# A change to a kernel

A Trainium2 kernel in Tile. Each change is traced through the code before it is run; then its result is given, and at the end why.

## The inputs

From the reference program:

~~~python
D_MODEL = 1024
BATCH = 1
SEQ = 256
DEPTH = 1
D_MIX = D_MODEL
D_CONV = D_MIX // 2
CONV_GROUPS = 8
D_GLA = D_MIX - D_CONV
GLA_HEADS = 4
HEAD_V = D_GLA // GLA_HEADS
HEAD_K = HEAD_V // 2
D_GLA_K = GLA_HEADS * HEAD_K
GATE_RANK = 16
GATE_NORMALIZER = 16.0
CHUNK = 64
D_FF = 2816
CONV_WIDTH = 3
EPS = 1e-6
SPLIT_SIZES = (D_CONV, D_CONV, D_CONV,
               D_GLA_K, D_GLA_K, D_GLA, D_GLA,
               GATE_RANK, GATE_RANK)
D_IN = sum(SPLIT_SIZES)
QBLK = 128
P_DIM = 256
MLA_HEADS = 8
Q_LORA = 256
KV_LORA = 128
NOPE_D = 64
ROPE_D = 32
V_D = 64
ROPE_THETA = 10000.0
ML_HEADS = 4
ML_HD = 128
ML_W = ML_HEADS * ML_HD
CONV_K = 4
MIX_W = MLA_HEADS * V_D + ML_W
IN_W = Q_LORA + KV_LORA + ROPE_D + ML_W + ML_W + ML_HEADS + ML_HEADS
N_GROUPS = 4
EXPERTS_PER_GROUP = 8
N_EXPERTS = N_GROUPS * EXPERTS_PER_GROUP
TOP_K = 2
D_EXPERT = 256
MOE_BLK = 128
_drawn_inputs = setup_inputs
def setup_inputs(seed=0):
    out = dict(first_inputs(seed))
    for name, value in second_inputs(seed + 1).items():
        if name != "x":
            out[name + "_2"] = value
    return out
def setup_inputs(seed=0):
    import zlib
    import numpy as np
    out = dict(_drawn_inputs(seed))
    spreads = {}
    factors = {'gate_bias_fwd': 2.871,
     'gate_bias_bwd': 2.804,
     'q_norm_g_2': 8.0,
     'kv_norm_g_2': 7.984,
     'conv_b_2': 3.882,
     'b_igate_2': 64.0,
     'mh_norm_g_2': 13.791,
     'ml_skip_2': 24.863,
     'b_router_group_2': 64.0,
     'b_router_expert_2': 42.057,
     'norm_ple_g_2': 64.0,
     'norm_ffn_g_2': 6.189}
    for name, (base, spread) in spreads.items():
        noise = np.random.default_rng([zlib.crc32(name.encode()), seed]).standard_normal(out[name].shape)
        drawn = base * np.exp(spread * noise) if base else spread * noise
        out[name] = jnp.asarray(drawn.astype(out[name].dtype))
    for name, factor in factors.items():
        out[name] = (out[name] * factor).astype(out[name].dtype)
    return out
~~~

## The kernel

This version passes the check below. Parts that the changes do not touch are left out, as marked.

~~~python
import collections
import itertools
import math
from contextlib import ExitStack
import numpy as np
import concourse.bass as bass
import concourse.tile as tile
from concourse import mybir
FT = mybir.dt.float32
FR = mybir.dt.float32r
BF = mybir.dt.bfloat16
I32 = mybir.dt.int32
U32 = mybir.dt.uint32
AF = mybir.ActivationFunctionType
OP = mybir.AluOpType
AX = mybir.AxisListType
PSUM = bass.MemoryType.PSUM
T = 256
D = 1024
KT = 8
FF = 22
EPS = 1e-6
QUADS = (0, 4, 6, 8, 10, 12, 14)
IN_QUADS = ((0, 4), (8, 24))
BUSY = 3
# ... lines 26 to 32 stand in the diff
    for name, n in (("g_mix", 8), ("g_ffn", 8), ("conv_a", 12),
                    ("gate_bias", 4), ("head_norm", 1), ("g_mix2", 8), ("g_q", 2),
                    ("g_kv", 1), ("conv_w", 16), ("conv_b", 4), ("mh_norm", 4), ("ml_skip", 4),
                    ("g_moe", 8), ("g_ple", 8), ("gate_if", 2), ("rope", 4)):
        COLS[name] = (at, n)
        at += n
    return at
NCOL = _col_layout()
WARM = 10
class Act:
# ... lines 43 to 60 left out
    def activation(self, out, in_, func, **kw):
# ... lines 62 to 65 left out
        if name:
            if self.load is not None:
                self.order(i.ins, self.load)
            self.users.append(i.ins)
        return i
class Kern:
    def __init__(self, ctx, tc, I, out):
        self.ctx, self.tc, self.I, self.out = ctx, tc, I, out
        self.keep = None
        self.nc = tc.nc
        self.V, self.A, self.PE, self.SP, self.G = self.nc.vector, Act(tc), self.nc.tensor, self.nc.sync, self.nc.gpsimd
    def col(self, name, i=0, rows=slice(None)):
        at, n = COLS[name]
        return self.cols[rows, at + i:at + i + 1]
    def split(self, hl, src, scale=None, eng=None):
        h, l = hl if isinstance(hl, tuple) else (hl[:, 0], hl[:, 1])
        if scale is None:
            a = self.A.activation(h, src, AF.Copy)
            v = (eng or self.V).tensor_tensor(l, src, h.bitcast(FT), op=OP.subtract)
        else:
            a = self.A.activation(h, src, AF.Copy, scale=scale)
            v = self.V.scalar_tensor_tensor(l, src, scale, h.bitcast(FT), op0=OP.mult, op1=OP.subtract)
        return a, v
    def two(self, name, shape):
        return [self.lp.tile(shape, FR, name=name, tag=f"hlA{i}") for i in range(2)]
# ... lines 91 to 94 left out
    def mm(self, ps, lhsT, rhs, first=True, last=True):
        return self.kept(self.PE.matmul(ps, lhsT, rhs, start=first, stop=last, skip_group_check=True))
    def warm(self, n, ps=None):
        ps = ps or self.bank()
        for _ in range(n):
            self.mm(ps, self.onb, self.onb[:, None].to_broadcast([128, 4, 128]))
        return ps
    def kept(self, i):
# ... lines 103 to 112 left out
    def bank(self, name="mm"):
        return self.pp.tile([128, 512], FT, name=name, tag="mm", bufs=4)
    def stream_init(self, raw, hl):
        self.raw_bufs, self.hl_bufs = raw, hl
        self.pages, self.where = [], []
        self.n_load = self.n_prep = self.n_take = 0
        self.raw_t, self.hl_t, self.raw_loads = {}, {}, []
        for _ in range(3):
            self.G.memset(self.wring.tile([128, 2, 1024], FR, name="hl", tag="hl", bufs=hl)[0:1, 0, 0:1].bitcast(FT), 0.0)
    def stream_add(self, dram, n_units):
        for u in range(n_units):
            if u % 2 == 0:
                self.pages.append((dram[u // 2], min(2, n_units - u)))
            self.where.append((len(self.pages) - 1, u % 2))
    def _load(self):
        j = self.n_load
        if j < len(self.pages):
            src, n = self.pages[j]
            t = self.raws.tile([128, 2048], FT, name="raw", tag="raw", bufs=self.raw_bufs)
            if j:
                self.raw_loads.append(self.SP.dma_start(t[:, 0:n * 1024], src[:, 0:n * 1024]))
# ... lines 134 to 137 left out
    def _prep(self, eng=None):
# ... lines 139 to 142 left out
        if u < self.n_first and u % 5 == 4:
            hl = self.b1.tile([128, 2, 1024], FR, name="hx", tag="hx")
        else:
            hl = self.wring.tile([128, 2, 1024], FR, name="hl", tag="hl", bufs=self.hl_bufs)
        for a in (0, 512) if u == 0 else (0,):
            b = 512 if u == 0 else 1024
            self.prepared = self.split(hl[:, :, a:a + b], self.raw_t[pg][:, i * 1024 + a:i * 1024 + a + b], eng=eng)
        self.hl_t[u] = hl
        self.n_prep += 1
        if i == self.pages[pg][1] - 1:
            del self.raw_t[pg]
            while self.n_load < min(len(self.pages), pg + 1 + self.raw_bufs):
                self._load()
    def take(self):
# ... lines 157 to 160 left out
        return self.hl_t.pop(u)
    def pump(self, after=(), most=4, eng=None, ahead=None):
        ahead = ahead or (4 if self.n_take < self.n_first - 5 else 3)
        for _ in range(min(most, self.n_take + ahead - self.n_prep, len(self.where) - self.n_prep)):
            self._prep(eng)
            self.keep_after(self.prepared, after)
# ... lines 167 to 169 left out
    def strips(self, extra=None, bank=None):
        bank = bank or self.bank
        ps = [bank(), bank()]
        for j in range(4):
            w = self.take().rearrange("p a (k n) -> p a k n", k=2)
            for k in range(2):
# ... lines 176 to 181 left out
                for i, (wh, x) in enumerate(passes):
                    for s in range(4):
                        self.last_mm = self.mm(ps[s // 2][:, (s % 2) * T:(s % 2 + 1) * T],
                                               w[:, wh, k, s * 128:(s + 1) * 128], x[:, kt],
                                               kt + i == 0 and s % 2 == 0, kt + i == KT + 1)
# ... lines 187 to 197 left out
    def run(self):
        tc, ctx = self.tc, self.ctx
        self.const = ctx.enter_context(tc.tile_pool(name="const", bufs=1))
        self.pp = ctx.enter_context(tc.tile_pool(name="psum", bufs=1, space=PSUM))
# ... lines 202 to 211 left out
        self.lp = ctx.enter_context(tc.tile_pool(name="long", bufs=1, reuse_waits="tile"))
# ... lines 213 to 215 left out
        with tc.tile_pool(name="b1", bufs=1) as self.b1:
# ... lines 217 to 221 left out
    def consts(self, done):
        V, G, c = self.V, self.G, self.const
# ... lines 224 to 226 left out
        G.iota(jp, pattern=[[1, 128]], base=0, channel_multiplier=-1)
        self.ident = c.tile([128, 128], FT, name="ident")
        v(V.tensor_scalar(self.ident, jp, 0, None, op0=OP.is_equal))
        self.ident1 = self.bm.tile([128, 128], FT, name="ident1")
        v(V.tensor_scalar(self.ident1, self.ident, 1.0, None, op0=OP.add))
        self.upper = self.bm.tile([128, 128], I32, name="upper")
        v(V.tensor_scalar(self.upper, jp, 0, None, op0=OP.is_gt))
        self.upb = c.tile([128, 128], BF, name="upb")
        v(V.tensor_scalar(self.upb, jp, 0, None, op0=OP.is_gt))
        G.memset(self.onesh, 1.0 / 128)
    def mixer(self, bm_cm):
        V, A, G, PE, SP = self.V, self.A, self.G, self.PE, self.SP
        I, b1, c, bm = self.I, self.b1, self.const, self.bm
        mm, mm3, col = self.mm, self.mm3, self.col
# ... lines 241 to 268 left out
        xHL = self.two("xHL", [128, KT, T])
# ... lines 270 to 272 left out
        for kt in range(KT):
# ... lines 274 to 280 left out
        for kt in range(0, KT, 2):
# ... lines 282 to 302 left out
        V.scalar_tensor_tensor(q, pq, 0.125, rb_b2, op0=OP.mult, op1=OP.mult)
        V.tensor_tensor(k, pk, rb_b2, op=OP.mult)
        self.consts(V.tensor_tensor(rb2, rb, rb, op=OP.mult))
# ... lines 306 to 364 left out
        ps = [[self.acc() for r in range(2)] for d in range(2)]
        at = bm.tile([128, 2, 2, 2, 128], FT, name="at")
# ... lines 367 to 416 left out
        V.tensor_tensor(gcr, pc, rb2_b2, op=OP.mult)
        V.tensor_tensor(u0, pv_, gcr, op=OP.mult)
# ... lines 419 to 445 left out
        V.tensor_tensor(gcr, pc, rb2_b2, op=OP.mult)
        pv_, pb = self.strips()
        V.tensor_tensor(u1, pv_, gcr, op=OP.mult)
# ... lines 449 to 453 left out
        for n, kt in enumerate(order[:6]):
            self.rows_product(acc, [self.take()], [yHL[kt // 4][:, :, kt % 4]], n == 0, False)
            self.pump()
        hls = [self.take(), self.take()]
        self.pump(most=1)
        self.rows_product(acc, hls, [yHL[kt // 4][:, :, kt % 4] for kt in order[6:]], False, True)
        xHL = self.two("xHL2", [128, KT, T])
# ... lines 461 to 467 left out
    def boundary(self, acc, g_row, g_next, xHL, fill):
        V, A, b1, col, x = self.V, self.A, self.b1, self.col, self.x
        y = b1.tile([128, 4, 512], FT, name="y", tag="w8")
        ss = b1.tile([128, 4], FT, name="ss", tag="ss")
        r = b1.tile([128, 2], FT, name="rp", tag="rp", bufs=2)
        before = {}
        def seq(eng, i):
            if eng in before:
                A.order(i.ins, before[eng].ins)
            before[eng] = i
            return i
        half = [slice(0, 512), slice(512, 1024)]
        def factor(t):
            for n in range(2):
                i = 2 * t + n
                seq("A", A.activation(y[:, i], acc[t][n], AF.Square, accum_out=ss[:, i:i + 1]))
            s, rt = ss[:, 2 * t:2 * t + 1], r[:, t:t + 1]
            seq("V", V.tensor_tensor(s, s, ss[:, 2 * t + 1:2 * t + 2], op=OP.add))
            seq("A", A.activation(rt, s, AF.Ln, bias=self.epsc[:, 0:1], scale=1.0 / D))
            seq("A", A.activation(rt, rt, AF.Exp, scale=-0.5))
        def added(t, n):
            i = 2 * t + n
            seq("V", V.scalar_tensor_tensor(y[:, i], acc[t][n], r[:, t:t + 1], g_row[:, half[n]], op0=OP.mult, op1=OP.mult))
            seq("V", V.tensor_tensor(x[:, t, half[n]], y[:, i], x[:, t, half[n]], op=OP.add))
        banks = {}
        def transposed(t, kts):
            for kt in kts:
                if kt // 2 not in banks:
                    banks[kt // 2] = self.acc("xt")
                at = (kt % 2) * T + t * 128
                self.PE.transpose(banks[kt // 2][:, at:at + 128], x[:, t, kt * 128:(kt + 1) * 128], self.ident)
        def of(kt):
            return banks[kt // 2][:, (kt % 2) * T:(kt % 2 + 1) * T]
        def high(kt):
            return seq("A", A.activation(xHL[0][:, kt], of(kt), AF.Copy, scale=col(g_next, kt)))
        def low(kt):
            return seq("V", V.scalar_tensor_tensor(xHL[1][:, kt], of(kt), col(g_next, kt), xHL[0][:, kt].bitcast(FT),
                                                   op0=OP.mult, op1=OP.subtract))
# ... lines 506 to 516 left out
        for kt in range(4):
            high(kt)
        seq("A", next(fill))
        for kt in range(4):
# ... lines 521 to 523 left out
        for kt in range(4, KT):
# ... lines 525 to 540 left out
        ps = self.bank()
        before = self.last_mm
# ... lines 543 to 554 left out
    def feed_forward(self):
        V, A, b1, tc = self.V, self.A, self.b1, self.tc
# ... lines 557 to 566 left out
        for n in range(NG + 1):
# ... lines 568 to 589 left out
            if n:
                a = aHL.pop(n - 1)
                if n == NG:
                    hls = [self.take(), self.take()]
# ... lines 594 to 606 left out
        xHL = self.two("x2HL", [128, KT, T])
# ... lines 608 to 612 left out
    def consts2(self, ff, done):
        V, A, G, SP, c, b2c, I, col = self.V, self.A, self.G, self.SP, self.const, self.b2c, self.I, self.col
# ... lines 615 to 622 left out
        at = COLS["g_moe"][0]
# ... lines 624 to 627 left out
        cs = self.cs = b2c.tile([128, T], FT, name="cs")
# ... lines 629 to 634 left out
        V.tensor_scalar(kk[r], kk[r], 12582912.0, None, op0=OP.add)
# ... lines 636 to 676 left out
    def block2(self):
        tc = self.tc
        V, A, G, PE, SP = self.V, self.A, self.G, self.PE, self.SP
        mm, mm3, col = self.mm, self.mm3, self.col
# ... lines 681 to 686 left out
        r3, cs = self.r3, self.cs
# ... lines 688 to 706 left out
        V.tensor_tensor(fz[g], pmi[g, 0], r3[g], op=OP.mult)
# ... lines 708 to 716 left out
        def compressed():
            pss = self.bank()
# ... lines 719 to 745 left out
        for b, ps in enumerate(self.strips(lambda kt: compressed() if kt == 4 else None, bank=self.acc)):
# ... lines 747 to 755 left out
        for b, ps in enumerate(pz):
# ... lines 757 to 855 left out
        def ml_scores(h):
# ... lines 857 to 862 left out
            if not ams:
                late.append(b2.tile([128, 4, 384], FT, name="late", tag="qT"))
# ... lines 865 to 931 left out
        list(ml_out(0))
# ... lines 933 to 940 left out
        hls = []
        def part(t, n, kts, c0=0, c1=512):
            ts, ns = slice(t * 128, (t + 1) * 128), slice(n * 512 + c0, n * 512 + c1)
            for kt in kts:
                mm3(acc[t][n][:, c0:c1], yH[:, kt, ts], yL[:, kt, ts], hls[kt][:, 0, ns], hls[kt][:, 1, ns], kt == 0,
                    kt == KT - 1)
        for kt in range(4):
            hls.append(self.take())
            for t in range(2):
                for n in range(2):
                    part(t, n, (kt,))
# ... lines 952 to 967 left out
        hls += [self.take() for _ in range(4)]
# ... lines 969 to 972 left out
        for kts in ((4, 5), (6, 7)):
            for n in range(2):
                part(0, n, kts)
# ... lines 976 to 979 left out
        part(1, 0, (4,))
        part(1, 1, (4,))
        part(1, 0, (5, 6))
        for n in range(2):
            self.x3_columns(0, n)
        part(1, 0, (7,))
        self.x3_rows(1, 0)
        self.x3_squares(1, 0, self.x3T[:, 1])
        part(1, 1, (5,))
        self.x3_logits(0, range(KT))
        self.x3_columns(1, 0)
        part(1, 1, (6, 7))
        pts = [self.bank(), self.bank()]
        seq = self.seq
# ... lines 994 to 997 left out
        for k in (0, 2):
            seq(V, self.x3_rows(1, 1, k * 128, k * 128 + 256))
            seq(A, A.activation(self.x3T[:, 0, k:k + 2].rearrange("p k m -> p (k m)"), self.x3[:, 1, 512 + k * 128:768 + k * 128],
                                AF.Square, accum_out=self.ss[:, 3 + k // 2:4 + k // 2]))
# ... lines 1002 to 1004 left out
        seq(V, V.tensor_tensor(self.ss[:, 3:4], self.ss[:, 3:4], self.ss[:, 4:5], op=OP.add))
# ... lines 1006 to 1008 left out
        self.x3_logits(1, range(4, KT))
# ... lines 1010 to 1012 left out
    def seq(self, e, i, n=None):
        for j in [i] if n is None else itertools.islice(i, n):
            if e in self.seqs:
                self.A.order(j.ins, self.seqs[e].ins)
            self.seqs[e] = j
    def x3_init(self, ps):
        self.x3_ps = ps
        self.x3 = self.x
        self.x3T = self.raws.tile([128, 2, KT, 128], FT, name="x3T", tag="raw", bufs=self.raw_bufs)
        self.ss = self.lp.tile([128, 5], FT, name="ss")
# ... lines 1023 to 1026 left out
        self.A.order(self.G.iota(p, pattern=[[0, 1]], base=0, channel_multiplier=1,
                                 allow_small_or_imprecise_dtypes=True).ins, self.summed.ins)
        self.V.tensor_scalar(q, p, 32.0, None, op0=OP.is_ge)
        for edge in (64.0, 96.0):
            self.V.scalar_tensor_tensor(q, p, edge, q, op0=OP.is_ge, op1=OP.add)
        self.V.scalar_tensor_tensor(q, q, 224.0, p, op0=OP.mult, op1=OP.add)
        self.V.tensor_scalar(r, p, 64.0, 192.0, op0=OP.is_ge, op1=OP.mult)
        self.V.tensor_tensor(r, r, p, op=OP.add)
        self.own = {True: q, False: r}
        self.pw = self.lp.tile([128, 32], FT, name="pw")
        for e in range(8):
            self.A.order(self.G.memset(self.pw[:, e::8], 0.5 ** e).ins, self.folded.ins)
    def x3_rows(self, t, n, c0=0, c1=512):
        at = self.x3[:, t, n * 512 + c0:n * 512 + c1]
        return self.V.tensor_tensor(at, self.x3_ps[t][n][:, c0:c1], at, op=OP.add)
    def x3_squares(self, t, n, junk):
        return self.A.activation(junk[:, 4 * n:4 * n + 4].rearrange("p k m -> p (k m)"),
                                 self.x3[:, t, n * 512:(n + 1) * 512], AF.Square, accum_out=self.ss[:, 2 * t + n:2 * t + n + 1])
    def x3_factor(self, t):
        s1, r = self.ss[:, 2 * t:2 * t + 1], self.r4[:, t:t + 1]
        i = [self.V.tensor_tensor(s1, s1, self.ss[:, 2 * t + 1:2 * t + 2], op=OP.add),
             self.A.activation(r, s1, AF.Ln, bias=self.epsc[:, 0:1], scale=1.0 / D),
# ... lines 1049 to 1052 left out
    def x3_columns(self, t, n, k0=0, k1=4, pt=None, vector=False):
        pt = pt or self.bank()
        for k in range(k0, k1):
            kt = 4 * n + k
            self.kept(self.PE.transpose(pt[:, k * 128:(k + 1) * 128], self.x3[:, t, kt * 128:(kt + 1) * 128], self.ident))
        dst, src = self.x3T[:, t, 4 * n + k0:4 * n + k1], pt[:, k0 * 128:k1 * 128].rearrange("p (k m) -> p k m", k=k1 - k0)
        return self.V.tensor_copy(dst, src) if vector else self.A.activation(dst, src, AF.Copy)
    def x3_logits(self, t, kts):
        if t not in self.logits:
            self.logits[t] = self.bank()
        for kt in kts:
            self.mm(self.logits[t][:, 0:36], self.x3T[:, t, kt], self.wr[:, kt], kt == 0, kt == KT - 1)
    slots = [15, 16, "hlB1", "hlB0", 9, 0, "raw", 1, 2, 4, 5, 6, 12, 11, 3, 7, 8, 10, "raw", 13, 14, "hlA0", "hlA1", 17, "raw"]
    NS = len(slots)
    def page_init(self):
        self.n_page, self.last_page = 0, None
        self.done, self.tiles = set(), {}
        self.ring_at = collections.deque((j, None) for j in self.slots)
        self.pHL = self.lp.tile([128, 2, 2, T], FR, name="pHL", tag="hlB1")
        self.keep_after(self.embedding(self.pHL, self.pl[:, 1, 512:].rearrange("p (k t) -> p k t", k=2)), self.mark)
        self.todo, down = [], []
        for g in UNITS:
            up = [k for j in range(4) for k in self.places(g, j)]
            self.todo += down + up if g == AFTER else up + down
            if g == LATE[0]:
# ... lines 1078 to 1084 stand in the diff
        return [(g, j), (g + 1, j)] if g in QUADS else [(g, j)]
    def page(self, src, dt=FT, key=None):
        j, _ = self.ring_at.popleft()
        self.n_page += 1
        if key is None or key[0] != "kept":
            self.ring_at.append((j, key))
        else:
            assert j != "raw"
        if j == "raw":
            t = self.raws.tile([128, 2048], dt, name="px", tag=j, bufs=self.raw_bufs)
        elif j in ("hlA0", "hlA1", "hlB0", "hlB1"):
            t = self.lp.tile([128, 2048], dt, name="pb", tag=j)
        else:
            t = self.first.pop(j, None) or self.rings[j].tile([128, 2048], dt, name="pg", tag=f"pg{j}")
        if src is not None:
            shape = {"q": 2} if len(src.shape) == 3 else {}
            i = self.SP.dma_start(t.rearrange("p (q n) -> p q n", **shape) if shape else t, src)
            if self.last_page is not None:
                self.A.order(i.ins, self.last_page.ins)
            self.last_page = i
        return t
    def load_pages(self, n=None):
        while self.todo and (self.n_page < n if n else self.ring_at[0][1] is None or self.ring_at[0][1] in self.done):
            g, j = k = self.todo.pop(0)
            I = self.I
            if g == "kept":
                self.tiles[k] = self.page(None, FR if j else FT, k)
                continue
            if g == "wpg":
                src = I["wpg"][j]
# ... lines 1115 to 1120 left out
            self.tiles[k] = self.page(src, key=k)
            self.epages[k] = self.tiles[k].rearrange("p (e k n) -> p e k n", **({"e": 2, "k": 2} if j < 5 else {"e": 4, "k": 2}))
    def used(self, g, parts):
        self.done.update(k for j in parts for k in self.places(g, j))
    def rsqrt_col(self, pool, out, x, n, eng=None):
        V = self.V
        yi = pool.tile([128, n], I32, name="rs_i", tag="rs_i", bufs=2)
        t = pool.tile([128, n], FT, name="rs_t", tag="rs_t", bufs=2)
        V.tensor_scalar(yi, x.bitcast(I32), 1, None, op0=OP.logical_shift_right)
        V.tensor_scalar(yi, yi, -1, 0x5f3759df, op0=OP.mult, op1=OP.add)
        y = yi.bitcast(FT)
        for i in range(3):
            if eng is not None:
                eng.tensor_tensor(t, y, y, op=OP.mult)
                eng.tensor_tensor(t, t, x, op=OP.mult)
                eng.tensor_scalar(t, t, -0.5, 1.5, op0=OP.mult, op1=OP.add)
                eng.tensor_tensor(out, t, y, op=OP.mult)
                y = out
                continue
            V.tensor_tensor(t, y, y, op=OP.mult)
            V.scalar_tensor_tensor(t, t, -0.5, x, op0=OP.mult, op1=OP.mult)
            V.scalar_tensor_tensor(out, t, 1.5, y, op0=OP.add, op1=OP.mult)
            y = out
    def moe(self):
        tc, lp = self.tc, self.lp
        V, A, G, PE, I = self.V, self.A, self.G, self.PE, self.I
        mm, col, seq = self.mm, self.col, self.seq
# ... lines 1148 to 1151 left out
        mp = self.mp = ctx.enter_context(tc.tile_pool(name="moe", bufs=1, side="right", reuse_waits="tile"))
        pages, load_pages = self.epages, self.load_pages
        load_pages(self.NS)
        def places(tile, g, base=0):
            n = 32 if g in QUADS else 64
            G.iota(tile.rearrange("p (e r) -> p e r", r=n), pattern=[[256, 128 // n], [1, n]], base=base,
                   channel_multiplier=0, allow_small_or_imprecise_dtypes=True)
            return tile
        scr = mp.tile([128, 452], FT, name="scr", tag="y")
        ic0 = places(scr[:, 308:436], UNITS[0], 512 * UNITS[0])
        ie = scr[0:1, 436:452].bitcast(BF)
        G.iota(ie, pattern=[[256, 32]], base=0, channel_multiplier=0, allow_small_or_imprecise_dtypes=True)
# ... lines 1164 to 1167 left out
        cw = mp.tile([128, 5, 2], FT, name="cw")
# ... lines 1169 to 1193 left out
        def gathered(i, pin=lambda e, j: None):
            xg = xgs[i] = mp.tile([128, KT, 128], FT, name="xg", tag="xg")
            for kt in range(KT):
                ps = gps[i, kt // 4][:, kt % 4 * 128:(kt % 4 + 1) * 128]
                if kt % 2:
                    pin(V, V.tensor_scalar(xg[:, kt], ps, col("g_moe", kt), None, op0=OP.mult))
                else:
                    pin(A, A.activation(xg[:, kt], ps, AF.Copy, scale=col("g_moe", kt)))
# ... lines 1202 to 1204 left out
        for _ in range(4):
# ... lines 1206 to 1217 left out
        counts = mp.tile([1, 34], I32, name="counts")
# ... lines 1219 to 1238 left out
        def codes_of(i):
            g = UNITS[i]
            if ics[0] != (g in QUADS):
                ics[:] = g in QUADS, places(lp.tile([128, 128], FT, name="ic", tag="route"), g)
            cu = mp.tile([128, 2, 2], FT, name="cu", tag="cu", bufs=2)
            V.tensor_scalar(cu, cw[:, 0:2], -512.0 * g, None, op0=OP.add)
            return ics[1], cu
        def places_of(i):
            ic, cu = codes_of(i)
            gh = ghs[i] = self.const.tile([128, 2, 128], FT, name="gh", tag="ones")
            for t in range(2):
                list(one_hot(ic, gh, t, cu[:, 0, t:t + 1], cu[:, 1, t:t + 1]))
# ... lines 1251 to 1257 left out
        def place_weights(i, ps):
            for t in range(2):
                mm(ps, ghs[i][:, t], cw[:, :, t], t == 0, t == 1)
            own = mp.tile([128, 8], FT, name="own", tag="own")
            V.tensor_scalar(own[:, 4:5], self.own[UNITS[i] in QUADS], 512.0 * UNITS[i], None, op0=OP.add)
            V.tensor_copy(own[:, 0:4], ps[:, 0:4])
            wts[i] = mp.tile([128, 2], FT, name="wt", tag="wt", bufs=2)
# ... lines 1265 to 1268 left out
        def tokens_of(i, to=None):
            gh = places_of(i)
            ps = self.bank()
            for t in range(2):
                self.kept(PE.transpose(ps[:, t * 128:(t + 1) * 128], gh[:, t], self.ident))
            gts[UNITS[i]] = mp.tile([128, T], FR, name="gt", tag="gt") if to is None else to
            A.activation(gts[UNITS[i]], ps[:, 0:T], AF.Copy)
# ... lines 1276 to 1279 left out
        def up(g, between=None):
            xg = xgs[UNITS.index(g)]
            ps = self.bank()
            for kt in range(KT):
                for es, pg, e in experts(g):
                    mm(ps[es], xg[:, kt, es], pages[pg, kt // 2][:, e, kt % 2], kt == 0, kt == KT - 1)
# ... lines 1286 to 1289 left out
        def glu(i, ps, a=None):
# ... lines 1291 to 1294 left out
        def act_t(a, ps, at=None):
            for f in range(2):
                self.kept(PE.transpose(ps[:, f * 128:(f + 1) * 128], a[:, f * 128:(f + 1) * 128], self.ident))
# ... lines 1298 to 1302 left out
        def down(g, at, n, busy=0):
            ps = yps[g, n] = self.bank()
            if busy:
                self.warm(busy, ps)
            if n == 0:
                for f in range(2):
                    for es, pg, e in experts(g):
                        mm(ps[es], at[:, f, es], pages[pg, 4][:, e, f], f == 0, f == 1)
                return self.used(g, (4,))
            for q in (0, 1) if n == 1 else (n - 2,):
                cs = slice(q * 256, q * 256 + 256) if n == 1 else slice(0, 256)
                for f in range(2):
                    for i, (es, pg, e) in enumerate(experts(g)):
                        w = pages[g + q, 5][:, i, f] if g in QUADS else pages[g, 5][:, 2 * q + e, f]
                        mm(ps[es, cs], at[:, f, es], w, f == 0 and (q == 0 or n > 1), f == 1)
            if n == 1 and g != SPARE:
                self.used(g, (5,))
            if n > 1:
                self.done.add((g + n - 2, 5))
        span = (0, 512), (512, 1024), (512, 768), (768, 1024)
        def rows(g, n, y=None):
            ys[g, n] = mp.tile([128, 2, 512], FR, name="y", tag="y") if y is None else y
            c0, c1 = span[n]
            i = self.split(ys[g, n], yps.pop((g, n))[:, 0:c1 - c0])
# ... lines 1327 to 1329 left out
        def scatter(g, n):
            gt, y = gts[g], ys.pop((g, n))
            c0, c1 = span[n]
            ps = [acc[t][c0 // 512][:, c0 % 512:c0 % 512 + c1 - c0] for t in range(2)]
            for t in range(2):
                for j in range(2):
                    mm(ps[t], gt[:, t * 128:(t + 1) * 128], y[:, j], j == 0 and g == UNITS[0], j == 1 and g == UNITS[-1])
        last = {}
        pu = up(UNITS[0], lambda: place_weights(0, self.bank()[:, 0:5]))
        ats = {}
        def kept(g, j):
            if g in LATE:
                return self.tiles["kept", j][:, LATE.index(g) * T:LATE.index(g) * T + T]
        for i, g in enumerate(UNITS[:-1]):
            prev, after = UNITS[i - 1] if i else None, UNITS[i + 1]
# ... lines 1345 to 1347 left out
            pending = prev is not None and g != AFTER and prev not in LATE
# ... lines 1349 to 1351 left out
            if pending:
                scatter(prev, 1)
            if prev in LATE:
                scatter(prev, 0)
            ps = self.bank()
            place_weights(i + 1, ps[:, 256:261])
            at = ats[g] = act_t(a, ps, kept(g, 0))
            if g != SPARE:
                pu = up(after)
            tokens_of(i, kept(g, 1))
            if after == UNITS[-1]:
                break
            down(g, at, 0)
            rows(g, 0)
            if g not in LATE:
                down(g, at, 1)
                scatter(g, 0)
            self.keep = None
            if g == SPARE:
                rows(g, 1)
                scatter(g, 1)
                load_pages()
                self.overflow(acc, cw, counts)
                self.used(g, (4, 5))
                pu = up(after)
            load_pages()
# ... lines 1378 to 1390 stand in the diff
            yield
            yield rows(g, n, yq[:, m % 2])
# ... lines 1393 to 1399 stand in the diff
        V, pw = self.V, self.pw
        lg, gl, eq, lm, other, rt, s = (scr[:, a:b] for a, b in ((0, 32), (32, 36), (36, 68), (68, 100), (164, 168),
                                                                 (168, 178), (178, 179)))
        oh = scr[:, 100:164].rearrange("p (n e) -> p n e", n=2)
        self.routed[t] = oh, rt
        yield V.scalar_tensor_tensor(scr[:, 0:36], self.logits[t][:, 0:36], self.r4[:, t:t + 1], self.br, op0=OP.mult,
                                     op1=OP.add)
# ... lines 1407 to 1429 left out
    def more_places(self, first, n_experts, rank, n, chunks, acc, cw, counts):
        V, A, G, PE, I, mp = self.V, self.A, self.G, self.PE, self.I, self.mp
        mm, col = self.mm, self.col
        pg = [self.tiles[k] for j in (4, 5) for k in self.places(SPARE, j)]
        NS = n * chunks
        ids = pg[3][:, 1536:1536 + NS]
        G.iota(ids, pattern=[[1, NS]], base=first * 256 + rank, channel_multiplier=0, allow_small_or_imprecise_dtypes=True)
        with self.tc.For_i(first // 2, (first + n_experts) // 2, 1) as pair:
            for half in range(2):
                count = self.nc.values_load(counts[:, bass.ds(pair * 2 + half, 1)], min_val=0, max_val=T)
                with self.tc.If(count > rank):
                    for j in range(5):
                        G.dma_start(pg[j // 2][:, (j % 2) * 1024:(j % 2 + 1) * 1024],
                                    I["we"][bass.ds(pair * 5 + j, 1), :, half * 1024:(half + 1) * 1024]
                                    .rearrange("o p n -> p (o n)"))
                    for q in range(2):
                        G.dma_start(pg[2][:, 1024:2048].rearrange("p (f q c) -> p q f c", f=2, q=2)[:, q],
                                    I["wq"][q, :, bass.ds(pair * 1024 + half * 512, 512)]
                                    .rearrange("p (f c) -> p f c", f=2))
                    gh = mp.tile([128, 2, NS], FT, name="gho", tag="y")
# ... lines 1450 to 1454 left out
                    xg = pg[3][:, 0:KT * NS].rearrange("p (k s) -> p k s", k=KT)
                    for kt in range(KT):
# ... lines 1457 to 1460 left out
                        V.tensor_scalar(xg[:, kt], ps[:, 0:NS], col("g_moe", kt), None, op0=OP.mult)
                    for q in range(chunks):
                        ps = self.bank()
                        for kt in range(KT):
                            w = pg[kt // 4].rearrange("p (k n) -> p k n", k=4)
                            mm(ps[0:n], xg[:, kt, q * n:(q + 1) * n], w[:, kt % 4], kt == 0, kt == KT - 1)
                        gt = mp.tile([128, T], FT, name="gto", tag="gt")
                        for t in range(2):
                            w = mp.tile([128, 2, n], FT, name="wo", tag="y")
# ... lines 1470 to 1484 left out
                        y = mp.tile([128, D], FT, name="yo", tag="y")
# ... lines 1486 to 1496 left out
    def tail(self, acc, part):
        mp = self.mp
        V, A, G, PE, SP, I = self.V, self.A, self.G, self.PE, self.SP, self.I
        last = self.last
        def seq(e, i):
            A.order(i.ins, last[e].ins)
            last[e] = i
            return i
        def split(hl, src, scale=None):
            for e, i in zip("AV", self.split(hl, src, scale)):
# ... lines 1507 to 1522 stand in the diff
                yield seq(e, i)
# ... lines 1524 to 1532 stand in the diff
            return xHL[t][:, :, cs], ps[:, 0:n]
        def squares(t, i, cs):
            n = cs.stop - cs.start
            seq("A", A.activation(tmp[:, t, 0:n], x4[:, t, cs], AF.Square, accum_out=ss[:, 3 * t + i:3 * t + i + 1]))
        def product(ps, t, ns, kt):
            ks = slice(kt * 128, (kt + 1) * 128)
            self.mm3(ps, xHL[t][:, 0, ks], xHL[t][:, 1, ks], hls[kt][:, 0, ns], hls[kt][:, 1, ns], kt == 0, kt == KT - 1)
        pss = {}
        def products(kt, t):
            for n in range(2):
# ... lines 1543 to 1549 stand in the diff
            for e, i in zip("AV", next(p)):
                seq(e, i)
# ... lines 1552 to 1632 stand in the diff
            seq("A", A.activation(ths[i], ps, AF.Tanh, scale=r5[:, t:t + 1]))
        def piece(i):
            t, cs = cuts[i]
            seq("V", V.scalar_tensor_tensor(ths[i], ths[i], 1.0, self.pl[:, t, cs], op0=OP.add, op1=OP.mult))
            seq("V", V.tensor_tensor(x4[:, t, cs], x4[:, t, cs], ths[i], op=OP.add))
        def square(i):
            t, cs = cuts[i]
            seq("A", A.activation(ths[i], x4[:, t, cs], AF.Square, accum_out=s6[:, i:i + 1]))
        def factor(t, s):
            A.activation(r6[:, t:t + 1], s, AF.Ln, bias=b6[:, t:t + 1], scale=1.0 / D)
            seq("A", A.activation(r6[:, t:t + 1], r6[:, t:t + 1], AF.Exp, scale=-0.5))
# ... lines 1644 to 1678 stand in the diff
def _unit(a):
    return np.ascontiguousarray(a).reshape(128, 1024)
def _pages(units):
    assert len(units) % 2 == 0
    u = np.stack(units).reshape(len(units) // 2, 2, 128, 1024).transpose(0, 2, 1, 3)
    return np.ascontiguousarray(u).reshape(len(units) // 2, 128, 2048)
def layout(x):
# ... lines 1686 to 1688 left out
    A["x"] = np.ascontiguousarray(g["x"][0].reshape(2, 128, D).transpose(1, 0, 2))
# ... lines 1690 to 1693 left out
        at, n = COLS[name]
# ... lines 1695 to 1711 left out
    at = COLS["gate_if"][0]
    cols[32:36, at] = g["b_igate_2"][0]
    cols[32:36, at + 1] = g["b_fgate_2"][0]
    at = COLS["rope"][0]
# ... lines 1716 to 1731 left out
    def four(w, starts):
        c4 = _strip(w, np.concatenate([ar(at, at + 128) for at in starts]))
        units.extend(_unit(c4[:, 2 * j:2 * j + 2]) for j in range(4))
# ... lines 1735 to 1741 left out
    for kt in (0, 1, 4, 5, 6, 7, 2, 3):
        units.append(_unit(w_out[kt * 128:(kt + 1) * 128]))
    w_ple = g["w_ple_2"][0].reshape(2, 128, 2, 512).transpose(2, 1, 0, 3)
    units.append(_unit(w_ple[0]))
    w_up, w_down = g["w_up"][0], g["w_down"][0]
    NG = FF // 2
    for n in range(NG + 1):
        for m in {NG - 2: (NG - 2, NG - 1), NG - 1: (), NG: ()}.get(n, (n,)):
            four(w_up, [(h * FF + 2 * m + i) * 128 for h in range(2) for i in range(2)])
        if n:
            for kt in (2 * n - 2, 2 * n - 1):
                units.append(_unit(w_down[kt * 128:(kt + 1) * 128]))
    units.append(_unit(w_ple[1]))
# ... lines 1755 to 1768 left out
    units.append(_unit(np.concatenate([w[:, :, :64].reshape(128, 512), w[:, :, 64:].reshape(128, 512)], 1)))
    w = g["w_uq_2"][0].reshape(2, 128, 8, 96).transpose(1, 2, 0, 3)
    w = np.concatenate([w, w[..., 64 + sw]], -1)
    for h in range(2):
        units.append(_unit(w[:, 4 * h:4 * h + 4]))
    units.append(np.zeros((128, 1024), f))
# ... lines 1775 to 1788 left out
    A["wpg"] = _pages([_unit(w[kt * 128:(kt + 1) * 128]) for kt in range(8)])
    A["g_final"] = np.ascontiguousarray(g["final_norm_g_2"])
    return A
def kernel(**inputs):
# ... lines 1793 to 1798 left out
    out = nc.dram_tensor("out", (128, 2, D), FT, kind="ExternalOutput").ap()
# ... lines 1800 to 1804 left out
    return np.ascontiguousarray(got.transpose(1, 0, 2)).reshape(1, T, D)
~~~

## The check

Each version is built for the chip and then run in the instruction-level simulator with its race detector on. The run must end, and the outputs must be finite and agree with the reference within bounds. A version can fail by a data race, a semaphore race, a deadlock, NaN or inf, wrong values, a read of memory that it has not written, or a refusal by the build. The simulator fills memory that was never written with NaN and refuses most reads of bytes that still belong to an earlier tile. Tile gives a tile its slot at its first write; tiles of one tag take their slots in the order in which the code first writes them, while other ready work may be reordered; a deadlock over slots is found when the kernel is built.

## Change 1, to the kernel above

~~~diff
--- before.py
+++ after.py
@@ -26,7 +26,7 @@
 UNITS = (4, 6, 2, 3, 0, 8, 10, 12, 14)
 SPARE = 6
 AFTER = UNITS[UNITS.index(SPARE) + 1]
-LATE = UNITS[-4:]
+LATE = UNITS[-5:]
 COLS = {}
 def _col_layout():
     at = 0
@@ -1078,7 +1078,7 @@
                 self.todo[-3:-3] = [("kept", 0), ("kept", 1)]
             down = [k for j in ((4,) if g in LATE else (4, 5)) for k in self.places(g, j)]
         third, fourth = [[(g + q, 5) for g in LATE] for q in range(2)]
-        self.todo += down + [("wpg", 0)] + third + [("wpg", 1), ("wpg", 2)] + fourth + [("wpg", 3)]
+        self.todo += (down + third[:2] + [("wpg", 0), third[2], ("wpg", 1), ("wpg", 2)] + third[3:] + fourth + [("wpg", 3)])
         self.epages = {}
     @staticmethod
     def places(g, j):
@@ -1378,13 +1378,13 @@
         ats[after] = act_t(glu(i + 1, pu), self.bank(), kept(after, 0))
         tokens_of(i + 1, kept(after, 1))
         load_pages()
+        yq = mp.tile([128, 2, 2, 256], FR, name="yq", tag="xg")
         down(g, at, 0)
         rows(g, 0)
         scatter(g, 0)
         down(after, ats[after], 0, BUSY)
         rows(after, 0)
         load_pages()
-        yq = self.tiles["kept", 1][:, 1024:].rearrange("p (m a n) -> p m a n", m=2, a=2)
         def part(n, m):
             g = LATE[m]
             down(g, ats[g], n)
@@ -1393,7 +1393,7 @@
             scatter(g, n)
             yield
         self.warm(BUSY)
-        scatter(after, 0)
+        self.scatter_last = lambda: scatter(after, 0)
         self.last = last
         self.tail(acc, part)
     def route(self, t, scr):
@@ -1507,16 +1507,15 @@
                 seq(e, i)
         wpg = [self.tiles["wpg", j] for j in range(4)]
         half = [slice(0, 512), slice(512, 1024)]
-        hls = [self.page(None, FR).rearrange("p (a n) -> p a n", a=2) for _ in range(KT - 1)]
-        xHL = [self.page(None, FR).rearrange("p (a n) -> p a n", a=2) for _ in range(2)]
-        hls.append(self.page(None, FR).rearrange("p (a n) -> p a n", a=2))
+        pages = [self.page(None, FR).rearrange("p (a n) -> p a n", a=2) for _ in range(KT + 2)]
+        hls, xHL = pages[:2] + pages[4:], pages[2:4]
         self.pl = self.page(self.pl_dram).rearrange("p (t n) -> p t n", t=2)
-        gf = mp.tile([128, D], FT, name="gf", tag="xg")
+        gf = self.page(None)[:, 0:D]
         SP.dma_start(gf, self.bcast_rows(I["g_final"], D))
         x4 = self.x3
         ss = mp.tile([128, 6], FT, name="ss5")
+        pre = mp.tile([128, 2], FT, name="pre")
         r5 = mp.tile([128, 2], FT, name="r5")
-        tmp = mp.tile([128, 2, 512], FT, name="tmp", tag="y")
         def weight(kt):
             for e, i in zip("AV", self.split(hls[kt], wpg[kt // 2][:, (kt % 2) * 1024:(kt % 2 + 1) * 1024],
                                              self.col("g_ple", kt))):
@@ -1524,9 +1523,15 @@
         def summed(t, cs):
             seq("V", V.tensor_tensor(x4[:, t, cs], acc[t][cs.start // 512][:, cs.start % 512:cs.start % 512 + cs.stop - cs.start],
                                      x4[:, t, cs], op=OP.add))
+        both = []
         def transposed(t, cs):
-            ps = self.bank()
             n = cs.stop - cs.start
+            if t and n == 256:
+                ps = both.pop()[:, n:2 * n]
+            else:
+                ps = self.bank()
+                if n == 256:
+                    both.append(ps)
             for k in range(n // 128):
                 at = cs.start + k * 128
                 self.kept(PE.transpose(ps[:, k * 128:(k + 1) * 128], x4[:, t, at:at + 128], self.ident))
@@ -1543,7 +1548,7 @@
                 if (t, n) not in pss:
                     pss[t, n] = self.acc() if t == 0 else self.bank()
                 product(pss[t, n], t, half[n], kt)
-        third, fourth = [[part(n, m) for m in range(4)] for n in (2, 3)]
+        third, fourth = [[part(n, m) for m in range(5)] for n in (2, 3)]
         c3, c4 = slice(512, 768), slice(768, 1024)
         def down(p):
             next(p)
@@ -1552,81 +1557,90 @@
         scatter = next
         w = [weight(kt) for kt in range(KT)]
         high = low = next
-        high(w[0])
+        down(third[0])
+        self.scatter_last()
+        tmp = mp.tile([128, 2, 512], FT, name="tmp", tag="y")
+        down(third[1])
         summed(0, half[0])
         summed(1, half[0])
-        low(w[0])
-        down(third[0])
         x = [transposed(t, half[0]) for t in range(2)]
+        scatter(third[0])
+        scatter(third[1])
         for t in range(2):
             split(*x[t])
-        down(third[1])
-        scatter(third[0])
+        list(w[0])
+        down(third[2])
+        products(0, 0)
         list(w[1])
-        products(0, 0)
-        scatter(third[1])
-        down(third[2])
-        squares(0, 0, half[0])
         products(0, 1)
+        scatter(third[2])
+        for t in range(2):
+            squares(t, 0, half[0])
+        products(1, 0)
+        list(w[2])
+        products(1, 1)
+        list(w[3])
         down(third[3])
-        scatter(third[2])
-        squares(1, 0, half[0])
-        products(1, 0)
+        products(2, 0)
+        down(third[4])
+        list(w[4])
         scatter(third[3])
-        list(w[2])
-        high(w[3])
+        products(2, 1)
+        scatter(third[4])
+        down(fourth[0])
         summed(0, c3)
         summed(1, c3)
-        low(w[3])
-        products(1, 1)
+        products(3, 0)
+        down(fourth[1])
+        list(w[5])
         x = [transposed(t, c3) for t in range(2)]
+        scatter(fourth[0])
+        down(fourth[2])
         for t in range(2):
             split(*x[t])
-        products(2, 0)
-        products(2, 1)
         for t in range(2):
             squares(t, 1, c3)
-        down(fourth[0])
-        list(w[4])
-        products(3, 0)
-        down(fourth[1])
-        scatter(fourth[0])
-        list(w[5])
-        down(fourth[2])
         products(3, 1)
         scatter(fourth[1])
+        down(fourth[3])
+        s1 = ss.rearrange("p (t n) -> p t n", t=2)
+        seq("V", V.tensor_tensor(pre, s1[:, :, 0], s1[:, :, 1], op=OP.add))
+        seq("V", V.tensor_scalar(pre, pre, 4.0 / D, 4 * EPS, op0=OP.mult, op1=OP.add))
         scatter(fourth[2])
+        down(fourth[4])
         products(4, 0)
-        down(fourth[3])
-        products(4, 1)
-        s1 = ss.rearrange("p (t n) -> p t n", t=2)
-        seq("V", V.tensor_tensor(s1[:, :, 0], s1[:, :, 0], s1[:, :, 1], op=OP.add))
         scatter(fourth[3])
-        list(w[6])
+        scatter(fourth[4])
+        high(w[6])
         high(w[7])
+        low(w[6])
         summed(0, c4)
         summed(1, c4)
-        low(w[7])
         for t in range(2):
             squares(t, 2, c4)
+        low(w[7])
+        products(4, 1)
+        x = [transposed(t, c4) for t in range(2)]
+        split(*x[0])
+        seq("V", V.scalar_tensor_tensor(pre, s1[:, :, 2], 4.0 / D, pre, op0=OP.mult, op1=OP.add))
+        split(*x[1])
+        self.rsqrt_col(mp, r5, pre, 2)
         products(5, 0)
-        x = [transposed(t, c4) for t in range(2)]
-        products(5, 1)
-        for t in range(2):
-            split(*x[t])
-        seq("V", V.tensor_tensor(s1[:, :, 0], s1[:, :, 0], s1[:, :, 2], op=OP.add))
-        V.tensor_scalar(s1[:, :, 0], s1[:, :, 0], 4.0 / D, 4 * EPS, op0=OP.mult, op1=OP.add)
-        self.rsqrt_col(mp, r5, s1[:, :, 0], 2)
+        for n in range(2):
+            for kt in (6, 7):
+                product(pss[0, n], 0, half[n], kt)
+        for kt in (5, 6, 7):
+            product(pss[1, 0], 1, half[0], kt)
+        product(pss[1, 1], 1, half[1], 5)
         out = self.page(None).rearrange("p (t n) -> p t n", t=2)
         s6 = mp.tile([128, 4], FT, name="s6")
         b6 = mp.tile([128, 2], FT, name="b6")
         r6 = mp.tile([128, 2], FT, name="r6")
         cuts = [(0, half[0]), (0, half[1]), (1, half[0]), (1, c3), (1, c4)]
         ths = [tmp[:, 0], tmp[:, 1], tmp[:, 0], tmp[:, 1, 0:256], tmp[:, 1, 256:512]]
-        for t, cs in cuts:
+        for cs in (c3, c4):
             for kt in (6, 7):
-                ps = pss[t, cs.start // 512][:, cs.start % 512:cs.start % 512 + cs.stop - cs.start]
-                product(ps, t, cs, kt)
+                product(pss[1, 1][:, cs.start - 512:cs.stop - 512], 1, cs, kt)
         def tanh(i):
             t, cs = cuts[i]
             ps = pss[t, cs.start // 512][:, cs.start % 512:cs.start % 512 + cs.stop - cs.start]
@@ -1644,35 +1658,36 @@
         def scaled(n):
             seq("A", A.activation(out[:, 0, half[n]], out[:, 0, half[n]], AF.Copy, scale=r6[:, 0:1]))
             SP.dma_start(self.out[:, 0, half[n]], out[:, 0, half[n]])
+        def gain(t, n):
+            seq("V", V.tensor_tensor(out[:, t, half[n]], x4[:, t, half[n]], gf[:, half[n]], op=OP.mult))
         tanh(0)
+        tanh(1)
         piece(0)
-        tanh(1)
+        square(0)
         piece(1)
-        square(0)
-        G.tensor_tensor(out[:, 0, half[0]], x4[:, 0, half[0]], gf[:, half[0]], op=OP.mult)
         tanh(2)
+        G.tensor_scalar(b6[:, 0:1], s6[:, 0:1], 1.0 / D, EPS, op0=OP.mult, op1=OP.add)
+        square(1)
+        gain(0, 0)
+        gain(0, 1)
         piece(2)
-        square(1)
-        G.tensor_scalar(b6[:, 0:1], s6[:, 0:1], 1.0 / D, EPS, op0=OP.mult, op1=OP.add)
-        G.tensor_tensor(out[:, 0, half[1]], x4[:, 0, half[1]], gf[:, half[1]], op=OP.mult)
         tanh(3)
+        gain(1, 0)
         piece(3)
         tanh(4)
-        piece(4)
         square(2)
         G.tensor_scalar(b6[:, 1:2], s6[:, 2:3], 1.0 / D, EPS, op0=OP.mult, op1=OP.add)
+        piece(4)
         factor(0, s6[:, 1:2])
         seq("V", V.scalar_tensor_tensor(tmp[:, 1], x4[:, 1, half[1]], 1.0, x4[:, 1, half[1]], op0=OP.mult, op1=OP.mult,
                                         accum_out=s6[:, 3:4]))
+        factor(1, s6[:, 3:4])
+        gain(1, 1)
         scaled(0)
         for n in range(2):
-            seq("V", V.tensor_tensor(out[:, 1, half[n]], x4[:, 1, half[n]], gf[:, half[n]], op=OP.mult))
-        factor(1, s6[:, 3:4])
-        seq("V", V.tensor_scalar(out[:, 1, half[0]], out[:, 1, half[0]], r6[:, 1:2], None, op0=OP.mult))
-        SP.dma_start(self.out[:, 1, half[0]], out[:, 1, half[0]])
+            seq("V", V.tensor_scalar(out[:, 1, half[n]], out[:, 1, half[n]], r6[:, 1:2], None, op0=OP.mult))
+            SP.dma_start(self.out[:, 1, half[n]], out[:, 1, half[n]])
         scaled(1)
-        seq("V", V.tensor_scalar(out[:, 1, half[1]], out[:, 1, half[1]], r6[:, 1:2], None, op0=OP.mult))
-        SP.dma_start(self.out[:, 1, half[1]], out[:, 1, half[1]])
 def _strip(w, cols):
     k = w.shape[0] // 128
     return w[:, cols].reshape(k, 128, -1).transpose(1, 0, 2)
~~~

### Trace

1. The diff, in order.
 - `LATE = UNITS[-5:]` gives (0, 8, 10, 12, 14) and affects `kept`, `pending` and `page_init`.
 - The end of `todo` is reordered.
 - `yq` moves from the kept page to `mp` tag "xg".
 - `scatter(after, 0)` becomes `self.scatter_last`.
 - The tail takes `hls` and `xHL` in another page order. `gf` becomes a ring page, `pre` is new, and `tmp` (tag "y") is made later.
 - c3/c4 transposes of both t share one bank.
 - There are five parts per column block, a new interleaving, new product loops, `rsqrt_col` on `pre`, and `gain` on Vector in place of GpSimd.

2. Kept pages. Page counts in `todo`: unit 4 gives 0-7, unit 6 gives 8-19, and unit 2 with its leading down pages gives 20-27. Unit 3 gives 28-33. Unit 0 adds ten, and the insertion at `[-3:-3]` puts the kept pages at 41 and 42. With 25 slots these are positions 16 and 17, rings 8 and 10, so `assert j != "raw"` holds. They replace pages 16 and 17, (4,4) and (5,4), which are done early. Are they present at `kept(0, 0)`? At the end of g=2 everything up to page 33 is done, so 41-43 load then, before unit 0's turn. Width: five slices of 256 make 1280 of 2048. `yq` no longer uses columns from 1024, so nothing overlaps.

3. Ring after the kept pages: 23 slots. Pages 43-65 replace p-25, later ones p-23. Unit 8 is 46-55, 10 is 56-65, 12 is 66-75, 14 is 76-85, and (14,4),(15,4) are 86, 87. Then (0,5) 88, (8,5) 89, wpg0 90, (10,5) 91, wpg1 92, wpg2 93, (12,5) 94, (14,5) 95, the fourth list 96-100, wpg3 101. Middle trip: `up(12)` needs 66-73 at the end of g=0 or g=8; 66 replaces 43, 73 replaces 50, an `up(8)` page already used. Last trip: 101 replaces 78, a page of `up(14)`. No holder in that range is undone, so `self.tiles["wpg", j]` exists for all four. The marking in `up` is in left-out lines, but it is unchanged.

4. Tail pages, which `page()` takes without checking `done`. 102-110 replace 79-87, whose reads are all traced before. 111 (`hls[7]`) replaces (0,5), 112 (`pl`) nominally (8,5), 113 (`gf`) wpg0, 114 (`out`) (10,5). `hls[7]` and `out` are first written after `down(third[0])` and `down(third[2])`. Can `pl` or `gf` overwrite something still needed?

5. `pl` is position 18, "raw". First writes decide: `pl` is written before `hls[0]` (102, also raw), so it takes the buffer of page 79, free after `up(14)`. `hls[0]` is first written at `list(w[0])` and can take the buffer of (8,5), whose last read is in `down(third[1])`, before it. No cycle.

6. `gf` has a real inversion: its DMA is traced before `weight(0)` and `weight(1)` read wpg0. The release of wpg0 depends on all its accessors, so the DMA waits for those splits. Do they wait on SP work behind it? SP's later transfers are only outputs; the page loads came before. The splits wait on Vector, Scalar and PE work that needs neither `gf` nor `pl`. The wait ends; `gf` is read first in `gain(0, 0)`, after that DMA.

7. `yq` is 2*2*256*4 = 4096 bytes, the size of `xg`. It is first written after `up(14)` has read the last `xg`. Halves alternate by m % 2: t0 h0, t1 h1, both scattered; t2 h0, scattered; t3 h1, t4 h0, both scattered. Does f0, again h0, hit t4? `scatter(third[4])` comes first. f2 follows scatter f0, f3 follows scatter f1, f4 follows scatter f2. Each rewrite follows its reader.

8. Tag "y". `rows(14, 0)` fills it, and `scatter_last` reads it before `tmp` is even made. The first `tmp` write is in `squares`. `down(third[0])` ahead of it writes `yq`. In the loop, unit 0's `y` is scattered at g=8 through `if prev in LATE`. Left-out lines hold the pending rows, keyed on `pending`, which needs `prev not in LATE`.

9. Sums. `summed(half[0])` follows `scatter_last`, `summed(c3)` follows third[4], `summed(c4)` follows fourth[4]. Each unit reaches each column block once: unit 0 does n=0 in the loop and n=2, 3 in the tail. The start flag belongs only to unit 4. `down(0, ., 2)` reads (0,5), n=3 reads (1,5), and both are loaded.

10. PSUM. `pss[0, n]` takes two accumulator banks after both half-0 sums free theirs. `pss[1, n]` takes two of four "mm" banks at `products(0, 1)`. The tightest place is the c3 bank plus the f2 bank: four live. f1's bank is freed by its own rows, and f2's rows precede the c3 splits. No slot cycle. Sharing: t=1 writes columns 256-511 of the popped tile and returns that slice. The Trainium skill's PSUM page says `first_mm` clears bits, not data, so t=0's transposes survive. The stack empties at both c3 and c4.

11. Products. t=0 gets kt 0-5 through `products`, then 6, 7 on both halves. t=1 half 0 gets 0-4, then 5, 6, 7. Half 1 gets 0-4, 5, then 6, 7 split over c3 and c4 at bank columns 0-255 and 256-511. Eight terms each. Weights precede: w0 before products(0,0), w1 before (0,1), w2 before (1,1), w3 before (2,0), w4 and w5 before (4,0), w6 and w7 before the end. xHL columns come from half 0, c3 and c4 splits before kt 0, 4 and 6.

12. Norms. `pre` = (s0+s1)*4/D + 4*EPS, plus s2*4/D: the old value. The squares that feed s0 and s1 are traced first, and s2's come before the third step. Shapes are [128, 2] on both sides.

13. Output. `square(0)` is before `tanh(2)` reuses `tmp[:, 0]`; `square(1)` is before `tanh(3)` reuses `tmp[:, 1]`; `square(2)` follows `piece(2)`. The Vector square over `tmp[:, 1]` follows pieces 3 and 4. `b6[:, 0]` uses s6[0], the factor adds s6[1]; row block 1 uses s6[2] and s6[3]. Each `gain` follows its pieces and precedes its scaling. Operands are SBUF on Vector, legal. `pre` adds 8 bytes per partition before padding.

14. Forecast: no fault found. The riskiest new access is the `gf` DMA into the slot of wpg0, traced before `weight(0)` and `weight(1)`. `gf = self.page(None)[:, 0:D]` only takes the slot at its first write, which the release of wpg0 holds back, and nothing those splits need stands behind it. The version should pass.

Verdict before the run: it passes the check (chance of passing: 83 in 100).

### Result

The version passed the check. It also gave the right result on a Trainium2 chip.

## Why change 1 passed

A near version deadlocked:

~~~text
DeadlockException: Deadlock detected!
Tile mm_6688 (needed by I-6689, InstMatmult from kernel.py::96) is waiting for a slot of tag 'mm' (without tag= or offset=, a tile's tag is its name) of pool 'psum' (bufs=4); all of that tag's slots are held by mm_6572, mm_6576, mm_6678, mm_6681.
If the tiles on a line above must be live at the same time, raise bufs= for their tag or give some of them another tag.
  line 1809, in kernel: with tile.TileContext(nc) as tc:
~~~

From that version to this one:

~~~diff
--- before.py
+++ after.py
@@ -1517,5 +1517,4 @@
         pre = mp.tile([128, 2], FT, name="pre")
         r5 = mp.tile([128, 2], FT, name="r5")
-        tmp = mp.tile([128, 2, 512], FT, name="tmp", tag="y")
         def weight(kt):
             for e, i in zip("AV", self.split(hls[kt], wpg[kt // 2][:, (kt % 2) * 1024:(kt % 2 + 1) * 1024],
@@ -1525,7 +1524,13 @@
             seq("V", V.tensor_tensor(x4[:, t, cs], acc[t][cs.start // 512][:, cs.start % 512:cs.start % 512 + cs.stop - cs.start],
                                      x4[:, t, cs], op=OP.add))
+        both = []
         def transposed(t, cs):
-            ps = self.bank()
             n = cs.stop - cs.start
+            if t and n == 256:
+                ps = both.pop()[:, n:2 * n]
+            else:
+                ps = self.bank()
+                if n == 256:
+                    both.append(ps)
             for k in range(n // 128):
                 at = cs.start + k * 128
@@ -1555,4 +1560,5 @@
         down(third[0])
         self.scatter_last()
+        tmp = mp.tile([128, 2, 512], FT, name="tmp", tag="y")
         down(third[1])
         summed(0, half[0])
@@ -1596,9 +1602,9 @@
             squares(t, 1, c3)
         products(3, 1)
+        scatter(fourth[1])
         down(fourth[3])
         s1 = ss.rearrange("p (t n) -> p t n", t=2)
         seq("V", V.tensor_tensor(pre, s1[:, :, 0], s1[:, :, 1], op=OP.add))
         seq("V", V.tensor_scalar(pre, pre, 4.0 / D, 4 * EPS, op0=OP.mult, op1=OP.add))
-        scatter(fourth[1])
         scatter(fourth[2])
         down(fourth[4])
~~~

The tightest place is the "mm" tag with `bufs=4`, between the c3 transposes and their splits. `pss[1, 0]` and `pss[1, 1]` stay open in two banks. `if t and n == 256: ps = both.pop()[:, n:2 * n]` puts both c3 transposes in one more bank, so `down(fourth[2])` gets the fourth.

The near version called `ps = self.bank()` for each t. The message's ids fit that code. `mm_6572` and `mm_6576` are likely the two `pss` banks. `mm_6678` and `mm_6681` are three ids apart, one tile and two transposes each. `scatter(fourth[0])` then has four matmuls, and `mm_6688` with `I-6689` is the bank and first matmul of `down(fourth[2])`.

Only `split(*x[t])` frees the transposed banks. It is traced after that unit's rows, and `seq` chains Scalar and Vector work in that order. Rows wait for the matmul, the matmul for a slot, the slot for the splits. The rule comes from the message and the printed code.

The near version also ran `down(fourth[3])` before `scatter(fourth[1])`. Both use `yq[:, m % 2]` with index 1, so the later rows would overwrite unscattered data: likely wrong values, not run. This version scatters first.

The trace in hindsight. The forecast was right. Step 10 decided it: two `pss` banks, one shared c3 bank and the f2 bank make four. Step 7 closed the other real risk, "f3 follows scatter f1".

Step 2 is false in "so 41-43 load then", placed at the end of g=2. Page 41 replaces 16, 42 replaces 17 and 43 replaces 18, all pages of unit 4; pages 25-40 replace 0-15, the up pages of units 4 and 6. They load at the end of g=4, and loading stops at page 45, which needs (6,4). This rests on `up` marking its pages in left-out lines, as do steps 2 and 3. Step 8 also leans on left-out lines for the pending rows.

The pass settles the doubts about `gf` over wpg0 and the raw slots.

To carry over. When accumulation or transpose work is interleaved with other users of a fixed set of PSUM banks, count the live banks at each new request and check whether the reader that frees one is ordered after that request. For a buffer halved by an index modulo two, check that each half is read before its next write.
